# A change to a kernel

A Trainium2 kernel in Tile for eight cores. Each change is traced through the code before it is run; then its result is given, and at the end why.

## The inputs

From the reference program:

~~~python
D_MODEL = 2048
BATCH = 1
SEQ = 256
DEPTH = 1
PLE_DIM = 256
R_HEADS = 16
R_HEAD = 64
R_WIDTH = R_HEADS * R_HEAD
DECAY_LORA = 64
AAA_LORA = 64
GATE_LORA = 160
R_GN_EPS = 64e-5
RWKV_COLS = 3 * R_WIDTH + DECAY_LORA + AAA_LORA + GATE_LORA
M_HEADS = 8
M_QK = 64
M_V = 128
M_WIDTH = M_HEADS * M_V
CONV_K = 4
CHUNK = 128
M_NORM_EPS = 1e-6
MLSTM_COLS = 2 * M_HEADS * M_QK + 2 * M_WIDTH + 2 * M_HEADS
GATE_COLS = 2 * D_MODEL
IN_COLS = RWKV_COLS + MLSTM_COLS + GATE_COLS
N_GROUPS = 4
EXPERTS_PER_GROUP = 8
N_EXPERTS = N_GROUPS * EXPERTS_PER_GROUP
TOP_K = 2
D_EXPERT = 512
MOE_BLOCK = 128
LN_EPS = 1e-5
ALPHA = (2 * DEPTH) ** 0.25
BETA = (8 * DEPTH) ** -0.25
kernel_name = 'hybrid_rwkv7_mlstm_hmoe_block'
F32 = jnp.float32
~~~

The reference program's inputs, by name, type and shape, before any split over the cores:

~~~text
x: bfloat16 [1, 256, 2048]
p: bfloat16 [1, 1, 256, 256]
w_in: bfloat16 [1, 2048, 10544]
mu_shift: bfloat16 [1, 3360]
w0: bfloat16 [1, 1024]
w_w2: bfloat16 [1, 64, 1024]
a0: bfloat16 [1, 1024]
w_a2: bfloat16 [1, 64, 1024]
w_g2: bfloat16 [1, 160, 1024]
k_k: bfloat16 [1, 1024]
k_a: bfloat16 [1, 1024]
r_k: bfloat16 [1, 16, 64]
lnx_w: bfloat16 [1, 1024]
lnx_b: bfloat16 [1, 1024]
conv_w: bfloat16 [1, 4, 1024]
conv_b: bfloat16 [1, 1024]
i_bias: bfloat16 [1, 8]
f_bias: bfloat16 [1, 8]
mh_w: bfloat16 [1, 1024]
b_gate: bfloat16 [1, 4096]
w_br: bfloat16 [1, 1024, 2048]
w_bm: bfloat16 [1, 1024, 2048]
w_out: bfloat16 [1, 2048, 2048]
ln1_w: bfloat16 [1, 2048]
ln1_b: bfloat16 [1, 2048]
w_rg: bfloat16 [1, 2048, 4]
b_rg: bfloat16 [1, 4]
w_re: bfloat16 [1, 2048, 32]
b_re: bfloat16 [1, 32]
w_gate: bfloat16 [1, 32, 2048, 512]
w_up: bfloat16 [1, 32, 2048, 512]
w_down: bfloat16 [1, 32, 512, 2048]
w_pg: bfloat16 [1, 2048, 2048]
w_ple: bfloat16 [1, 256, 2048]
ln2_w: bfloat16 [1, 2048]
ln2_b: bfloat16 [1, 2048]
~~~

## The kernel

This version passes the check below. Parts that the changes do not touch are left out, as marked.

~~~python
import math
import contextlib
import concourse.bass as bass
import concourse.tile as tile
from concourse import mybir
F32 = mybir.dt.float32
BF = mybir.dt.bfloat16
U8 = mybir.dt.uint8
I32 = mybir.dt.int32
ACT = mybir.ActivationFunctionType
ALU = mybir.AluOpType
AX = ("core_a", "core_b", "hbm")
RG = [list(range(8))]
ALPHA = 2.0 ** 0.25
CDEC = 0.5 * math.exp(-0.5)
CAP = 64
NR = 17
def input_shard_spec():
    return {
        "w_w2": (None, None, AX), "w_a2": (None, None, AX), "w_g2": (None, None, AX),
        "w0": (None, AX), "a0": (None, AX), "k_k": (None, AX), "k_a": (None, AX),
        "lnx_w": (None, AX), "lnx_b": (None, AX), "r_k": (None, AX, None),
        "i_bias": (None, AX), "f_bias": (None, AX), "mh_w": (None, AX),
        "w_br": (None, None, AX), "w_bm": (None, None, AX), "w_out": (None, None, AX),
        "w_pg": (None, None, AX), "w_ple": (None, None, AX),
        "w_gate": (None, AX, None, None), "w_up": (None, AX, None, None),
        "w_down": (None, AX, None, None),
    }
def kernel(tc, ins, outs):
    nc = tc.nc
    V, S, G, PE, SY = nc.vector, nc.scalar, nc.gpsimd, nc.tensor, nc.sync
# ... lines 32 to 36 left out
    with es:
        P = es.enter_context(tc.sbuf_pool(name="pers", bufs=1))
        RW = es.enter_context(tc.sbuf_pool(name="ring", bufs=11))
        PS = es.enter_context(tc.psum_pool(name="ps", bufs=4))
        QS = es.enter_context(tc.psum_pool(name="qs", bufs=2))
        GS = es.enter_context(tc.psum_pool(name="gs", bufs=2))
        esA = contextlib.ExitStack()
        W = esA.enter_context(tc.sbuf_pool(name="stage1", bufs=1))
        W2 = esA.enter_context(tc.sbuf_pool(name="stage1r", bufs=2))
        _n = [0]
        def ps(shape, dt=F32, pool=None):
            _n[0] += 1
            if pool is not None:
                return pool.tile(shape, dt, tag="q", name=f"ps{_n[0]}")
            return PS.tile(shape, dt, tag="ps", name=f"ps{_n[0]}")
        def sb(shape, dt, name, pool=P, tag=None):
            if tag:
                return pool.tile(shape, dt, name=name, tag=tag)
            return pool.tile(shape, dt, name=name)
        moe_ring = [None, 0]
        def ring(n=4096):
            _n[0] += 1
            if moe_ring[0] is not None:
                c = moe_ring[1]
                moe_ring[1] += 1
                if c in (10, 11, 22, 23):
                    return moe_ring[0].tile([128, n], BF, tag="w2", name=f"rw{_n[0]}")
            return RW.tile([128, n], BF, tag="w", name=f"rw{_n[0]}")
        def tt(out, a, b, op, eng=V):
            return eng.tensor_tensor(out=out, in0=a, in1=b, op=op)
        def ts(out, a, s1, s2, o0, o1=None, eng=V):
            if o1 is None:
                return eng.tensor_scalar(out=out, in0=a, scalar1=s1, scalar2=None, op0=o0)
            return eng.tensor_scalar(out=out, in0=a, scalar1=s1, scalar2=s2, op0=o0, op1=o1)
        def stt(out, a, s, b, o0, o1):
            return V.scalar_tensor_tensor(out=out, in0=a, scalar=s, in1=b, op0=o0, op1=o1)
        def act(out, in_, func, bias=None, scale=None):
            kw = {}
            if bias is not None:
                kw["bias"] = bias
            if scale is not None:
                kw["scale"] = scale
            return S.activation(out=out, in_=in_, func=func, **kw)
        def mm(out, lhsT, rhs, start, stop):
            PE.matmul(out, lhsT, rhs, start=start, stop=stop)
        nhalf = sb([128, 4], F32, "nhalf")
        V.memset(nhalf[:], -0.5)
        def rsqrt(name, out, x, n, eps, op=ALU.add, pool=None):
            xe = sb([128, n], F32, name + "xe", pool or W)
            ts(xe[:], x, eps, None, op)
            return tt(out, xe[:], nhalf[:, 0:n], ALU.pow, G)
# ... lines 88 to 124 left out
        def rowb(name, src, n):
            t = sb([128, n], BF, name)
            G.dma_start(out=t[:], in_=src.partition_broadcast(128))
            return t
# ... lines 129 to 131 left out
        def wcols(dst, col, n, q=4):
            for j in range(0, 16, q):
                SY.dma_start(out=dst[:, j:j + q, :], in_=w_in[0, j * 128:(j + q) * 128, ds(col, n)].rearrange("(j p) c -> p j c", p=128))
        LW = 288
# ... lines 136 to 219 left out
        msk = sb([128, 2, 128], U8, "msk", W)
        stt(msk[:, 0, :], xr[:], 1.0, ltm[:], ALU.is_equal, ALU.mult)
        ts(msk[:, 1, :], kx[:], 1.0, None, ALU.is_equal)
        stp = sb([128, 3, 128], BF, "stp", W)
        for q in range(3):
            ts(stp[:, q, :], kx[:], float(2 << (2 * q)), None, ALU.is_ge)
        for q in range(2):
            tt(stp[:, q, :], stp[:, q, :], stp[:, q + 1, :], ALU.subtract)
        MM0 = sb([128, 2, 2, 128], BF, "MM0", W)
        MT0 = sb([128, 2, 2, 128], BF, "MT0", W)
        V.tensor_copy(out=MM0[:].rearrange("p c h t -> p (c h) t"), in_=idn[:].unsqueeze(1).to_broadcast([128, 4, 128]))
        V.tensor_copy(out=MT0[:].rearrange("p c h t -> p (c h) t"), in_=idn[:].unsqueeze(1).to_broadcast([128, 4, 128]))
        ET = sb([128, 2, 3, 2, 128], BF, "ET", W)
        T3 = sb([128, 2, 3, 2, 128], BF, "T3", W)
        KR = sb([128, 2, 2, 2, 128], BF, "KR", W)
# ... lines 235 to 237 left out
        def busy(n, after):
            p = ps([128, 512], pool=QS)
            with tc.issue_after(after.ins):
                for _ in range(n):
                    mm(p[:], idn[:], wpl[:].rearrange("p a b -> p (a b)"), True, True)
        def proj(w, c0, n, pool=None, after=None):
            if after is not None:
                with tc.issue_after(after.ins):
                    return proj(w, c0, n, pool)
            p = ps([n, 256], pool=pool)
            for j in range(16):
                wj = w[j // 8][:, j % 8, c0:c0 + n] if isinstance(w, list) else w[:, j, c0:c0 + n]
                last_mm[0] = PE.matmul(p[:], wj, xT[:, j, :], start=j == 0, stop=j == 15)
            return p
        def shift(name, p, mu, om_, n, odt=F32):
            rot = name in ("wa", "g1", "g2")
            zp = sb([n, 257], F32, name + "zp", W2, tag="zp")
            V.memset(zp[:, 0:1], 0.0)
            act(zp[:, 1:257], p, ACT.Copy, scale=mu)
            z = sb([n, 256], odt, name + "z", W2 if rot else W, tag="zt" if rot else None)
            stt(z[:], p, om_, zp[:, 0:256], ALU.mult, ALU.add)
            return z
        def shifti(name, p, i, odt=F32):
            return shift(name, p[:], cols[:, i:i + 1], omu[:, i:i + 1], 128, odt)
# ... lines 262 to 304 left out
        Q = sb([128, 257], F32, "Q", W)
# ... lines 306 to 320 left out
        kk = sb([128, 256], F32, "kk", W, tag="t_kk")
        stt(kk[:], zk[:], cols[:, 7:8], rn[:], ALU.mult, ALU.mult)
        bb = sb([128, 256], F32, "bb", W, tag="t_bb")
        tt(bb[:], kk[:], av[:], ALU.mult)
# ... lines 325 to 328 left out
        def c2(a):
            return a.rearrange("p (c t) -> p c t", c=2)
        LT = [sb([128, 2, 128], BF, f"LT{c}", W) for c in range(2)]
        for c in range(2):
            sl = slice(c * 128, (c + 1) * 128)
            for h in range(2):
                hs = slice(64 * h, 64 * h + 64)
                tt(KR[hs, c, 0, h, :], kk[hs, sl], ep[hs, c, 0:128], ALU.mult)
            last_v = tt(Bn[:, sl], bb[:, sl], en[:, c, :], ALU.mult)
            pls = ps([128, 2, 128], pool=QS)
            pl = ps([128, 2, 128])
            mm(pls[:].rearrange("p a b -> p (a b)"), Bn[:, sl], KR[:, c, 0].rearrange("p a b -> p (a b)"), True, True)
            for h in range(2):
                last_l = PE.matmul(pl[:, h, :], KR[:, c, 0, h, :], Bn[:, sl], start=True, stop=True)
            act(LT[c][:], pls[:], ACT.Copy)
            V.copy_predicated(out=MM0[:, c], mask=msk[:, 0, :].unsqueeze(1).to_broadcast([128, 2, 128]), data=pl[:])
# ... lines 345 to 348 left out
        MM = [MM0[:, c] for c in range(2)]
        MT = [MT0[:, c] for c in range(2)]
# ... lines 351 to 411 left out
        for h in range(2):
            hs = slice(64 * h, 64 * h + 64)
            tt(KR[hs, :, 1, h, :], c2(zr[hs, :]), ep[hs, :, 1:129], ALU.mult, G)
        zv = shifti("v", proj(wv, 0, 128, GS, last_l), 2, BF)
# ... lines 416 to 420 left out
        BK = sb([128, 2, 128], BF, "BK", W)
# ... lines 422 to 425 left out
        for c in range(2):
            sl = slice(c * 128, (c + 1) * 128)
            for q0, n, lhs, r in ((0, 1, Bn, KR[:, c, 1].rearrange("p b t -> p (b t)")), (1, 2, Kn, KR[:, c].rearrange("p a b t -> p (a b t)"))):
                p = ps([128, n, 2, 128], pool=QS)
                mm(p[:].rearrange("p a b t -> p (a b t)"), lhs[:, sl], r, True, True)
                if c == 0:
                    for a in range(n):
# ... lines 433 to 451 left out
        for c in range(2):
            p = ps([128, 2, 64])
            for h in range(2):
                hs = slice(64 * h, 64 * h + 64)
                if c == 1:
                    mm(p[:, h, :], KR[:, 1, 0, h, :], Ssb[:], True, False)
# ... lines 458 to 463 left out
            U = sb([128, 2, 64], BF, f"U{c}", W)
            act(U[:], p[:], ACT.Copy)
            if c == 0:
                p = ps([128, 64])
                for h in range(2):
                    hs = slice(64 * h, 64 * h + 64)
                    mm(p[hs, :], BK[:, 1, hs], vT[:, 0, hs], True, False)
                    mm(p[hs, :], BK[:, 0, hs], U[:, h, :], False, True)
                ts(Ssb[:], p[:], sdec[:], None, ALU.mult)
            yp = ps([128, 2, 64])
            for h in range(2):
                hs = slice(64 * h, 64 * h + 64)
                if c == 1:
                    mm(yp[:, h, :], KR[:, 1, 1, h, :], Ssb[:], True, False)
# ... lines 478 to 501 left out
        lf = ea
        stt(lf[:], zf[:], 0.0, ea[:], ALU.min, ALU.subtract)
        Fc = sb([1, 256], F32, "Fc", W)
        V.tensor_tensor_scan(out=Fc[:], data0=ones[0:1, :], data1=lf[:], initial=0.0, op0=ALU.mult, op1=ALU.add)
        rows = sb([1, 3, 256], F32, "rows", W)
        tt(rows[:, 0, :], irow[:], Fc[:], ALU.subtract)
        V.tensor_tensor_scan(out=rows[:, 1, :], data0=ones[0:1, :], data1=rows[:, 0, :], initial=-3.0e38, op0=ALU.mult, op1=ALU.max)
        tt(rows[:, 2, :], Fc[:], rows[:, 1, :], ALU.add)
# ... lines 510 to 520 left out
        act(ct[:], ca[:], ACT.Tanh, scale=0.5)
        stt(ct[:], ct[:], 1.0, ca[:], ALU.add, ALU.mult)
        mq = sb([64, 256], BF, "mq", W)
        mk_ = sb([64, 256], BF, "mk_", W)
# ... lines 525 to 535 left out
        for t in range(2):
# ... lines 537 to 547 left out
            for h in range(2):
                stt(yn[:, h, :], yp[:, h, :], mv[:, h, 0:1], lw_h[:, h, :], ALU.subtract, ALU.mult)
            yb = sb([128, 2, 64], BF, f"yb{t}", W)
            for h in range(2):
                stt(yb[:, h, :], yn[:, h, :], rs[:, h:h + 1], bv_h[:, h, :], ALU.mult, ALU.add)
            p = ps([128, 128], BF)
            PE.transpose(p[:], yb[:].rearrange("p a b -> p (a b)"), idn[:])
# ... lines 555 to 562 left out
        def bcast(i, every, mine, **kw):
            n = cc.remote_dma_broadcast_einops(every, mine, remote_sem=cc.sems[i], **kw)
            sent = nc.cur_bb.bb.instructions[-1]
            cc.wait_inc(cc.sems[i], n, acquire=[every])
            return sent
# ... lines 568 to 580 left out
        for t in range(2):
            stt(om[:, t, :], om[:, t, :], 1.0, mhh[:], ALU.add, ALU.mult)
        pM = ps([128, 256], pool=QS)
        pc = ps([128, 2, 2], pool=QS)
# ... lines 585 to 599 left out
        ST = sb([128, 3, 128], BF, "ST", W)
# ... lines 601 to 614 left out
        for t in range(2):
            st = sb([128, 6], F32, f"mst{t}", W)
            V.bn_stats(out=st[:], in_=pn_[:, t, 0:128])
            V.bn_aggr(out=mv[:, t, :], in_=st[:])
        stt(den[:, 0, :], den[:, 1, :], 1e-6, mv[:, :, 1], ALU.mult, ALU.add)
        with tc.issue_after(sent_y):
            rsqrt("rm", den[:, 1, :], den[:, 0, :], 2, 1e-37, ALU.max)
        hm = sb([128, 2, 128], F32, "hm", W)
        yb = sb([128, 2, 128], BF, "ymb", W)
        for t in range(2):
            stt(hm[:, t, :], pn_[:, t, 0:128], mv[:, t, 0:1], om[:, t, :], ALU.subtract, ALU.mult)
        for t in range(2):
            ts(yb[:, t, :], hm[:, t, :], den[:, 1, t:t + 1], None, ALU.mult)
# ... lines 628 to 639 left out
        W = es.enter_context(tc.sbuf_pool(name="stage2", bufs=1, reuse_waits="tile"))
# ... lines 641 to 643 left out
        for t in range(2):
            p = ps([128, 2, 128])
            for j in range(2):
                for c in range(8):
                    with tc.issue_after(ym_t.ins):
                        mm(p[:, j, :], wb[:, 0, c, 128 * j:128 * j + 128], yra[t][:, c, :], c == 0, c == 7)
            stt(u1[:, t], gt[:, 0, :, t * 128:(t + 1) * 128], 1.0, p[:], ALU.add, ALU.mult)
        for t in range(2):
            p = ps([128, 2, 128])
            for j in range(2):
                for c in range(8):
                    last_mix = PE.matmul(p[:, j, :], wb[:, 1, c, 128 * j:128 * j + 128], yma[:, c, t * 128:(t + 1) * 128], start=c == 0, stop=c == 7)
            stt(u2[:, t], gt[:, 1, :, t * 128:(t + 1) * 128], 1.0, p[:], ALU.add, ALU.mult)
            last_mt = tt(mixT[t][:], u1[:, t], u2[:, t], ALU.add)
            bcast(3 + t, mal[:, t], mixT[t][:], repeat="R p a t -> S p R a t")
        x1m = [sb([128, 134], F32, f"x1m{t}", W) for t in range(2)]
        for t in range(2):
# ... lines 661 to 664 left out
            xq = x1m[t][:, 0:128].bitcast(BF)
            stt(xq, p[:], 0.5, xc[:, t, :], ALU.mult, ALU.add)
            V.bn_stats(out=x1m[t][:, 128:134], in_=xq)
            bcast(5 + t, x1a[:, t], x1m[t][:], repeat="R p f -> S p R f")
# ... lines 669 to 729 left out
        OH = sb([128, 2, 4, CAP], BF, "OH", W)
        OHw = sb([128, 2, 4, CAP], BF, "OHw", W)
        OHT = sb([128, 2, 256], BF, "OHT", W)
# ... lines 733 to 742 left out
        def ple(t, a):
            for j in range(16):
                mm(pple[a][:, t * 128:(t + 1) * 128], wpg[:, j, a * 128:(a + 1) * 128], x1T[:, j, t * 128:(t + 1) * 128], j == 0, j == 15)
        prt = ps([128, 2, NR], pool=QS)
        prk = ps([128, 2, 4], pool=QS)
        for t in range(2):
# ... lines 749 to 761 left out
            with tc.issue_after(last_cp.ins):
                ts(xh[:, t, :].rearrange("p (a b) -> p a b", a=8), x1a[:, t, :, 0:128].bitcast(BF), mv[:, t, 0:1], l1r[:, t:t + 1], ALU.subtract, ALU.mult)
            stt(lg[:, t, :], rcc[:, 1, :], mv[:, t, 0:1], prt[:, t, :], ALU.mult, ALU.add)
            stt(lg[:, t, :], lg[:, t, :], l1r[:, t:t + 1], rcc[:, 0, :], ALU.mult, ALU.add)
            V.tensor_reduce(out=gm[:, t:t + 1], in_=lg[:, t, 0:4], axis=mybir.AxisListType.X, op=ALU.max)
            V.max(out=t8[:, t, :], in_=lg[:, t, 4:12])
            tt(gsel[:, t:t + 1], lg[:, t, 16:17], gm[:, t:t + 1], ALU.is_ge)
            last_mo = stt(mo[:, t, :], lg[:, t, 12:16], t8[:, t, 1:2], gsel[:, t:t + 1].to_broadcast([128, 4]), ALU.is_ge, ALU.mult)
            ts(rk[:, t], mo[:, t], -4096.0, 4096.0, ALU.mult, ALU.add)
        for t in range(2):
# ... lines 772 to 781 left out
        lw1 = sb([128, 2, 2, 256], BF, "lw1", W)
        lw2 = sb([128, 2, 2, 256], BF, "lw2", W)
        with tc.issue_after(pow_l.ins):
            for dst, names in ((lw1, ("ln1_w", "ln1_b")), (lw2, ("ln2_w", "ln2_b"))):
                for q, nm in enumerate(names):
                    for g in range(4):
# ... lines 788 to 812 left out
        flg = sb([1, 1], I32, "flg", W)
        stt(cnt[:, 0:4], pcn[:], CAP + 0.5, bits[:], ALU.is_gt, ALU.mult)
        ts(cnt[:, 4:8], pcn[:], 128.5, 16.0, ALU.is_gt, ALU.mult)
        tt(cnt[:, 0:4], cnt[:, 0:4], cnt[:, 4:8], ALU.add)
        V.tensor_reduce(out=cnt[:, 8:9], in_=cnt[:, 0:4], axis=mybir.AxisListType.X, op=ALU.add)
        V.tensor_copy(out=flg[:], in_=cnt[:, 8:9])
        c4 = sb([128, 2, 8], F32, "c4", W)
        ge = sb([128, 2, 4], F32, "ge", W)
        tt(ge[:], lg[:, :, 0:4], gm[:].unsqueeze(2).to_broadcast([128, 2, 4]), ALU.subtract)
        act(ge[:], ge[:], ACT.Exp)
        el = sb([128, 2, 5], F32, "el", W)
        tt(el[:, :, 0:4], lg[:, :, 12:16], t8[:, :, 0:1].to_broadcast([128, 2, 4]), ALU.subtract)
        tt(el[:, :, 4:5], t8[:, :, 1:2], t8[:, :, 0:1], ALU.subtract)
        act(el[:], el[:], ACT.Exp)
        V.tensor_reduce(out=c4[:, :, 0:1], in_=ge[:], axis=mybir.AxisListType.X, op=ALU.add)
        stt(c4[:, :, 1:2], el[:, :, 4:5], 1.0, c4[:, :, 0:1], ALU.add, ALU.mult)
        ts(c4[:, :, 1:2], c4[:, :, 1:2], 2.0, None, ALU.mult)
        V.reciprocal(out=c4[:, :, 2:3], in_=c4[:, :, 1:2])
        tt(own[:], el[:, :, 0:4], c4[:, :, 2:3].to_broadcast([128, 2, 4]), ALU.mult)
        for t in range(2):
            tt(OHw[:, t], OH[:, t], own[:, t, :].unsqueeze(2).to_broadcast([128, 4, CAP]), ALU.mult)
        late.close()
        def onehots():
            for pr in range(2):
                p = ps([128, 2, 128], BF, pool=QS)
                for t in range(2):
                    PE.transpose(p[:, t, :], OHw[:, t, 2 * pr:2 * pr + 2, :].rearrange("p a b -> p (a b)"), idn[:])
                S.copy(out=OHT[:, pr, :], in_=p[:].rearrange("p a b -> p (a b)"))
        ET_ = mybir.EngineType
        CE = (ET_.PE, ET_.Activation, ET_.DVE)
        def onehot(dst, e, s0, n):
            for t in range(2):
                tt(dst[:, t, :], iot2[:, s0:s0 + n], rk[:, t, e:e + 1].to_broadcast([128, n]), ALU.is_equal)
        H2 = sb([128, 4, 4, 64], BF, "H2o", W)
        ho = sb([128, 2, 256], BF, "ho", W)
        OH2T = sb([128, 4, 256], BF, "OH2T", W)
        povf = sb([128, 2, 8, 256], BF, "povf", W)
        with tc.issue_after(sent_ym):
            G.memset(povf[:].rearrange("p a b c -> p (a b c)"), 0.0)
        def swish(h_, gate, up, w):
            th_ = sb([128, 512], F32, "tho", W, tag="xo")
            act(th_[:, 0:w], gate, ACT.Tanh, scale=0.5)
            stt(th_[:, 0:w], th_[:, 0:w], 1.0, gate, ALU.add, ALU.mult)
            tt(h_, th_[:, 0:w], up, ALU.mult)
        def flip(dst, h_, n):
            p = ps([128, 4, n], BF, pool=QS)
            for f in range(4):
                PE.transpose(p[:, f, :], h_[:, f * 128:(f + 1) * 128], idn[0:n, 0:n])
            S.copy(out=dst, in_=p[:])
        def weighted(oh, e, dst, n):
            for t in range(2):
                tt(oh[:, t, :], oh[:, t, :], own[:, t, e:e + 1].to_broadcast([128, n]), ALU.mult)
            p = ps([128, 256], pool=GS)
            for r0 in range(0, 128, n):
                for t in range(2):
                    mm(p[r0:r0 + n, t * 128:(t + 1) * 128], oh[:, t, :], idn[:], True, True)
            V.tensor_copy(out=dst, in_=p[:])
        def over(e, wts):
            xo = sb([128, 16, 64], BF, f"xo{e}", W, tag="xo")
            for h in range(2):
                p = ps([128, 8, 64], pool=QS)
                for jj in range(8):
                    j = 8 * h + jj
                    for t in range(2):
                        mm(p[:, jj, :], xh[:, t, j * 128:(j + 1) * 128], oh4[:, t, e, :], t == 0, t == 1)
                if h:
                    for jj in range(8):
                        j = 8 + jj
                        act(xo[:, j, :], p[:, jj, :], ACT.Identity, bias=l1[:, 1, j:j + 1], scale=l1[:, 0, j:j + 1])
                else:
                    tt(xo[:, 0:8, :], p[:], l1[:, 0, 0:8].unsqueeze(2).to_broadcast([128, 8, 64]), ALU.mult)
                    tt(xo[:, 0:8, :], xo[:, 0:8, :], l1[:, 1, 0:8].unsqueeze(2).to_broadcast([128, 8, 64]), ALU.add)
            pg = [ps([128, 256], pool=GS) for _ in range(2)]
            for q in range(2):
                for j in range(16):
                    for h in range(2):
                        mm(pg[q][64 * h:64 * h + 64, :], xo[:, j, :], wts[q][j // 8][:, j % 8, 256 * h:256 * h + 256], j == 0, j == 15)
            swish(ho[:, e % 2, :], pg[0][:], pg[1][:], 256)
        def over_down(e, dh, wd):
            if dh == 0:
                p = ps([128, 2, 2, 64], BF, pool=QS)
                for b in range(2):
                    PE.transpose(p[:, b].rearrange("p a s -> p (a s)"), ho[:, e % 2, b * 128:(b + 1) * 128], idn[:])
                S.copy(out=H2[:, e].rearrange("p (a b) s -> p a b s", a=2), in_=p[:].rearrange("p b a s -> p a b s"))
            y2 = sb([128, 512], BF, f"y2{e}{dh}", W, tag=f"y2{dh}")
            py = ps([128, 512], pool=QS)
            for f in range(4):
                for n in range(2):
                    mm(py[64 * n:64 * n + 64, :], H2[:, e, f, :], wd[:, f, n * 512:(n + 1) * 512], f == 0, f == 3)
            V.tensor_copy(out=y2[:, 0:256], in_=py[:, 0:256])
            S.copy(out=y2[:, 256:512], in_=py[:, 256:512])
            for i2 in (0, 2, 1, 3):
                hs = slice(64 * (i2 // 2), 64 * (i2 // 2) + 64)
                p = ps([128, 2, 256], pool=GS if i2 % 2 else QS)
                o = povf[:, dh, 2 * i2:2 * i2 + 2, :]
                for a in range(2):
                    i = 2 * (i2 % 2) + a
                    if i2 % 2:
                        mm(p[:, a, :], idn[:], o[:, a, :], True, False)
                    mm(p[:, a, :], y2[hs, i * 128:(i + 1) * 128], OH2T[hs, e, :], i2 % 2 == 0, True)
                if i2 % 2:
                    S.copy(out=o, in_=p[:])
                else:
                    tt(o, p[:], o, ALU.add)
        flag = nc.values_load(flg[0:1, 0:1], engines=CE, min_val=0, max_val=79)
        most = nc.values_load(flg[0:1, 0:1], engines=CE + (ET_.Pool,), min_val=0, max_val=79)
        pall = sb([128, 2, 8, 8, 32], BF, "pall", tag="A")
        fin = sb([128, 8, 2, 256], BF, "fin", tag="B")
        plea = sb([128, 8, 2, 32], BF, "plea")
        blk2 = contextlib.ExitStack()
        cc = blk2.enter_context(tc.collective(replica_groups=RG, sems=5, shared_outs=[pall[:], fin[:], plea[:]]))
        H = [sb([128, 4, CAP], BF, f"H{e}", W) for e in range(4)]
        oh4 = sb([128, 2, 4, 64], BF, "oh4", W)
        def over_onehots():
            ohw4 = sb([128, 2, 4, 64], BF, "ohw4", W, tag="own2")
            for t in range(2):
                with tc.issue_after(last_xs.ins):
                    tt(oh4[:, t], iot2[:, 64:128].unsqueeze(1).to_broadcast([128, 4, 64]), rk[:, t].unsqueeze(2).to_broadcast([128, 4, 64]), ALU.is_equal)
                tt(ohw4[:, t], oh4[:, t], own[:, t, :].unsqueeze(2).to_broadcast([128, 4, 64]), ALU.mult)
            for e in range(4):
                p = ps([128, 256], pool=GS)
                for r0 in (0, 64):
                    for t in range(2):
                        with tc.issue_after(last_gu[0].ins):
                            mm(p[r0:r0 + 64, t * 128:(t + 1) * 128], ohw4[:, t, e, :], idn[:], True, True)
                S.copy(out=OH2T[:, e, :], in_=p[:])
        def load_gu(e, nm):
            res = []
            for h in range(2):
                r_ = ring()[:].rearrange("p (j c) -> p j c", c=512)
                for j in range(8):
                    SY.dma_start(out=r_[:, j, :], in_=ins[nm][0, e, (8 * h + j) * 128:(8 * h + j + 1) * 128, :])
                res.append(r_)
            return res
        def swiglu(dst, pg, name, n):
            th_ = sb([128, 4, n], F32, name, W, tag=name)
            act(th_[:], pg[:, 0], ACT.Tanh, scale=0.5)
            stt(th_[:], th_[:], 1.0, pg[:, 0], ALU.add, ALU.mult)
            tt(dst, th_[:], pg[:, 1], ALU.mult)
        last_gu = [None]
        def gate_up(e):
            wts = [load_gu(e, "w_gate"), load_gu(e, "w_up")]
            def run(dst, x, name):
                pg = ps([128, 2, 4, CAP])
                for q in range(2):
                    for f in range(4):
                        for j in range(16):
                            last_gu[0] = PE.matmul(pg[:, q, f, :], wts[q][j // 8][:, j % 8, f * 128:(f + 1) * 128], x(j), start=j == 0, stop=j == 15)
                swiglu(dst, pg, name, CAP)
            run(H[e][:], lambda j: XsT[:, j, e * CAP:(e + 1) * CAP], "sth")
            if e == 0:
                with tc.issue_after(last_gu[0].ins):
                    onehots()
                over_onehots()
            with tc.issue_after(last_gu[0].ins), tc.If((flag & (1 << e)) > 0):
                over(e, wts)
        Y = sb([128, 2, 2048], BF, "Y", W, tag="x1T")
        def load_down(e, dh):
            r_ = ring()[:].rearrange("p (f c) -> p f c", c=1024)
            for n in range(2):
                for f in range(4):
                    SY.dma_start(out=r_[:, f, n * 512:(n + 1) * 512], in_=ins["w_down"][0, e, f * 128:(f + 1) * 128, dh * 1024 + n * 512:dh * 1024 + (n + 1) * 512])
            return r_
        def loads(pr, dh):
            return [load_down(2 * pr + i, dh) for i in range(2)]
        def down(pr, dh, wd):
            for n in range(2):
                py = ps([128, 512])
                for f in range(4):
                    for i in range(2):
                        mm(py[64 * i:64 * i + 64, :], H[2 * pr + i][:, f, :], wd[i][:, f, n * 512:(n + 1) * 512], f == 0, f == 3)
                (V.tensor_copy if n else S.copy)(out=Y[:, pr, dh * 1024 + n * 512:dh * 1024 + (n + 1) * 512], in_=py[:])
        def down_over(pr, dhs, wds):
            with tc.If((flag & (3 << 2 * pr)) > 0):
                for i in range(2):
                    with tc.If((flag & (1 << 2 * pr + i)) > 0):
                        for dh in dhs:
                            over_down(2 * pr + i, dh, wds[dh][i])
        def rest():
            n = 128
            xo = [sb([128, 8, n], BF, f"xo3{h}", W, tag=f"u{h + 1}") for h in range(2)]
            w3 = sb([128, 4, 512], BF, "w3", tag="gt")[:]
            for e in range(4):
                oh = sb([128, 2, n], BF, f"oh3{e}", W, tag="mixT0")
                onehot(oh, e, 128, n)
                for j0 in range(0, 16, 4):
                    p = ps([128, 4, n], pool=QS)
                    for jj in range(4):
                        j = j0 + jj
                        for t in range(2):
                            mm(p[:, jj, :], xh[:, t, j * 128:(j + 1) * 128], oh[:, t, :], t == 0, t == 1)
                    for jj in range(4):
                        j = j0 + jj
                        act(xo[j // 8][:, j % 8, :], p[:, jj, :], ACT.Identity, bias=l1[:, 1, j:j + 1], scale=l1[:, 0, j:j + 1])
                pg = [ps([128, 512], pool=QS) for _ in range(2)]
                for q, nm in enumerate(("w_gate", "w_up")):
                    for j0 in range(0, 16, 4):
                        G.dma_start(out=w3, in_=ins[nm][0, e, j0 * 128:(j0 + 4) * 128, :].rearrange("(j p) c -> p j c", p=128))
                        for j in range(4):
                            mm(pg[q][:], xo[(j0 + j) // 8][:, (j0 + j) % 8, :], w3[:, j, :], j0 + j == 0, j0 + j == 15)
                h_ = sb([128, 512], BF, f"h3{e}", W, tag="y20")
                swish(h_[:], pg[0][:], pg[1][:], 512)
                H3 = sb([128, 4, n], BF, f"H3{e}", W, tag="H3")
                flip(H3[:], h_, n)
                OH3T = sb([128, 256], BF, f"OH3T{e}", W, tag="mixT1")
                weighted(oh, e, OH3T[:], n)
                for dh in range(2):
                    for q in range(2):
                        G.dma_start(out=w3, in_=ins["w_down"][0, e, :, dh * 1024 + q * 512:dh * 1024 + (q + 1) * 512].rearrange("(f p) c -> p f c", p=128))
                        py = ps([128, 512], pool=QS)
                        for f in range(4):
                            mm(py[:], H3[:, f, :], w3[:, f, :], f == 0, f == 3)
                        y3 = sb([128, 512], BF, f"y3{e}{dh}{q}", W, tag="oh3y")
                        S.copy(out=y3[:], in_=py[:])
                        for i2 in range(2):
                            p = ps([128, 2, 256], pool=QS)
                            for a in range(2):
                                i = 2 * i2 + a
                                mm(p[:, a, :], y3[:, i * 128:(i + 1) * 128], OH3T[:], True, True)
                            o = povf[:, dh, 4 * q + 2 * i2:4 * q + 2 * i2 + 2, :]
                            tt(o, p[:], o, ALU.add)
        gate_up(0)
        gate_up(1)
        plem = sb([128, 8, 2, 32], BF, "plem", W)
        mrx = sb([128, 2, 2, 128], F32, "mrx", W, tag="u1")
        mrb = sb([128, 2, 256], F32, "mrb", W, tag="u2")
        p = ps([128, 2, 256], pool=QS)
        for t in range(2):
            with tc.issue_after(last_xs.ins):
                V.tensor_copy(out=mrx[:, 0, t, :], in_=mv[:, t, 0:1].to_broadcast([128, 128]))
                V.tensor_copy(out=mrx[:, 1, t, :], in_=l1r[:, t:t + 1].to_broadcast([128, 128]))
        for q in range(2):
            for t in range(2):
                mm(p[:, q, t * 128:(t + 1) * 128], mrx[:, q, t, :], idf[:], True, True)
        S.copy(out=mrb[:], in_=p[:])
        for a in range(2):
            sg = sgs[a]
            stt(sg[:], mrb[:, 0, :], pgb[:, a, 0:1], sg[:], ALU.mult, ALU.add)
            tt(sg[:], sg[:], mrb[:, 1, :], ALU.mult)
            act(sg[:], sg[:], ACT.Tanh, bias=pgb[:, a, 1:2], scale=0.5)
            stt(plem[:, :, a, :], sg[:].rearrange("p (s t) -> p s t", s=8), 1.0, pls2[:, a].rearrange("p (s t) -> p s t", s=8), ALU.add, ALU.mult)
        bcast(0, plea[:], plem[:], rearrange="R p S a t -> S p R a t")
        own2 = sb([128, 2, 256], BF, "own2", W, tag="own2")
        with tc.issue_after(last_xs.ins):
            V.memset(own2[:], 0.0)
        for t in range(2):
            V.tensor_copy(out=own2[:, t, t * 128:(t + 1) * 128], in_=idn[:])
        sel = sb([128, 2, 32], BF, "sel", W)
        V.tensor_copy(out=sel[:], in_=own2[:, :, ds(pid_v * 32, 32)])
        base = sb([128, 512], F32, "base", tag="xc")
        p = ps([128, 512], pool=QS)
        for dh in range(2):
            for g in range(4):
                c = (dh * 4 + g) * 256
                for t in range(2):
                    mm(p[32 * g:32 * g + 32, dh * 256:dh * 256 + 256], sel[:, t, :], xh[:, t, c:c + 256], t == 0, t == 1)
        stt(base[:], p[:], ALPHA, lw1[:, 0].rearrange("p a b -> p (a b)"), ALU.mult, ALU.mult)
        stt(base[:], lw1[:, 1].rearrange("p a b -> p (a b)"), ALPHA, base[:], ALU.mult, ALU.add)
        wd = [loads(0, dh) for dh in range(2)]
        for dh in range(2):
            down(0, dh, wd[dh])
        down_over(0, (0, 1), wd)
        gate_up(2)
        with tc.If(most > 15):
            rest()
        gate_up(3)
        part = sb([128, 2, 8, 8, 32], BF, "part", W, tag="xh")
        pT = [ps([128, 256], pool=QS) for _ in range(2)]
        acc = sb([128, 512], F32, "acc", W)
        st2 = sb([128, 2, 6], F32, "st2", W)
        wd = [loads(1, dh) for dh in range(2)]
        for dh in range(2):
            down(1, dh, wd[dh])
            down_over(1, (dh,), wd)
            for i2 in range(4):
                pc_ = ps([128, 2, 256])
                for a in range(2):
                    i = 8 * dh + 2 * i2 + a
                    mm(pc_[:, a, :], idn[:], povf[:, dh, 2 * i2 + a, :], True, False)
                    for pr in range(2):
                        last_c = PE.matmul(pc_[:, a, :], Y[:, pr, i * 128:(i + 1) * 128], OHT[:, pr, :], start=False, stop=pr == 1)
                o = part[:, dh, :, 2 * i2:2 * i2 + 2, :]
                (V.tensor_copy if i2 % 2 else S.copy)(out=o, in_=pc_[:].rearrange("p a (s t) -> p s a t", s=8))
            bcast(1 + dh, pall[:, dh], part[:, dh], rearrange="R p S a t -> S p R a t")
        for dh in range(2):
            for a in range(2):
                for r in range(9):
                    with tc.issue_after(last_c.ins):
                        for g in range(4):
                            i = 2 * g + a
                            if r == 0:
                                src = plea[:, 4 * dh + g, a, :]
                            else:
                                src = pall[:, dh, r - 1, i, :]
                            mm(pT[dh][32 * g:32 * g + 32, a * 128:a * 128 + 128], src, idn[:], r == 0, r == 8)
            sl = slice(dh * 256, dh * 256 + 256)
            tt(acc[:, sl], pT[dh][:], base[:, sl], ALU.add)
            V.bn_stats(out=st2[:, dh, :], in_=acc[:, sl])
        mg = sb([128, 4], F32, "mg", W)
        V.bn_aggr(out=mg[:, 0:2], in_=st2[:].rearrange("p a b -> p (a b)"))
        stt(mg[:, 1:2], mg[:, 0:1], mg[:, 0:1], mg[:, 1:2], ALU.mult, ALU.add)
        grp = sb([128, 4, 32], F32, "grp")
        for g in range(4):
            for q in range(4):
                V.tensor_scalar(out=grp[32 * g:32 * g + 32, q, :], in0=idf[32 * g:32 * g + 32, 32 * g:32 * g + 32], scalar1=0.25, scalar2=None, op0=ALU.mult)
        p = ps([128, 2], pool=QS)
        mm(p[:], grp[:].rearrange("p a b -> p (a b)"), mg[:, 0:2], True, True)
        ms = sb([128, 4], F32, "ms", W)
        V.tensor_copy(out=ms[:, 0:2], in_=p[:])
        stt(ms[:, 2:3], ms[:, 0:1], ms[:, 0:1], ms[:, 1:2], ALU.mult, ALU.subtract)
        ts(ms[:, 2:3], ms[:, 2:3], -1.0, 0.0, ALU.mult, ALU.max)
        rsqrt("l2r", ms[:, 3:4], ms[:, 2:3], 1, 1e-5, pool=W)
        o1 = sb([128, 512], BF, "o1", W, tag="sg0")
        o2 = sb([128, 2, 256], BF, "o2", W, tag="sg1")
        for dh in range(2):
            sl = slice(dh * 256, dh * 256 + 256)
            ts(o1[:, sl], acc[:, sl], ms[:, 0:1], ms[:, 3:4], ALU.subtract, ALU.mult)
            tt(o1[:, sl], o1[:, sl], lw2[:, 0, dh, :], ALU.mult)
            tt(o2[:, dh, :], o1[:, sl], lw2[:, 1, dh, :], ALU.add)
            bcast(3 + dh, fin[:, :, dh, :], o2[:, dh, :], repeat="R p f -> S p R f")
            for g in range(4):
                SY.dma_start(out=outs[0][0, :, dh * 1024 + g * 256:dh * 1024 + (g + 1) * 256].rearrange("(r t) c -> t r c", r=8), in_=fin[32 * g:32 * g + 32, :, dh, :])
        blk2.close()
        if len(outs) > 1:
            dbg = outs[1]
            SY.dma_start(out=dbg[0:128, 0:128], in_=yTr[0][:])
            SY.dma_start(out=dbg[0:128, 128:256], in_=yTr[1][:])
            SY.dma_start(out=dbg[0:128, 256:512], in_=yTm[:])
            for t in range(2):
                for j in range(2):
                    SY.dma_start(out=dbg[128:256, j * 256 + t * 128:j * 256 + t * 128 + 128], in_=mixT[t][:, j, :])
            SY.dma_start(out=dbg[256:384, 0:4096], in_=x1T[:].rearrange("p a t -> p (a t)"))
            SY.dma_start(out=dbg[384:512, 0:4096], in_=pall[:].rearrange("p a b c d -> p (a b c d)"))
~~~

## The check

Each version is built for the chip and then run in the instruction-level simulator with its race detector on. The run must end, and the outputs must be finite and agree with the reference within bounds. A version can fail by a data race, a semaphore race, a deadlock, NaN or inf, wrong values, a read of memory that it has not written, or a refusal by the build. The simulator fills memory that was never written with NaN and refuses most reads of bytes that still belong to an earlier tile. Tile gives a tile its slot at its first write; tiles of one tag take their slots in the order in which the code first writes them, while other ready work may be reordered; a deadlock over slots is found when the kernel is built.

## Change 1, to the kernel above

~~~diff
--- before.py
+++ after.py
@@ -1012,7 +1012,7 @@
                             mm(pg[q][:], xo[(j0 + j) // 8][:, (j0 + j) % 8, :], w3[:, j, :], j0 + j == 0, j0 + j == 15)
                 h_ = sb([128, 512], BF, f"h3{e}", W, tag="y20")
                 swish(h_[:], pg[0][:], pg[1][:], 512)
-                H3 = sb([128, 4, n], BF, f"H3{e}", W, tag="H3")
+                H3 = sb([128, 4, n], BF, f"H3{e}", W, tag="y21")
                 flip(H3[:], h_, n)
                 OH3T = sb([128, 256], BF, f"OH3T{e}", W, tag="mixT1")
                 weighted(oh, e, OH3T[:], n)
@@ -1073,9 +1073,9 @@
             down(0, dh, wd[dh])
         down_over(0, (0, 1), wd)
         gate_up(2)
+        gate_up(3)
         with tc.If(most > 15):
             rest()
-        gate_up(3)
         part = sb([128, 2, 8, 8, 32], BF, "part", W, tag="xh")
         pT = [ps([128, 256], pool=QS) for _ in range(2)]
         acc = sb([128, 512], F32, "acc", W)
@@ -1126,9 +1126,10 @@
         o2 = sb([128, 2, 256], BF, "o2", W, tag="sg1")
         for dh in range(2):
             sl = slice(dh * 256, dh * 256 + 256)
-            ts(o1[:, sl], acc[:, sl], ms[:, 0:1], ms[:, 3:4], ALU.subtract, ALU.mult)
-            tt(o1[:, sl], o1[:, sl], lw2[:, 0, dh, :], ALU.mult)
-            tt(o2[:, dh, :], o1[:, sl], lw2[:, 1, dh, :], ALU.add)
+            stt(o1[:, sl], acc[:, sl], ms[:, 0:1], lw2[:, 0, dh, :], ALU.subtract, ALU.mult)
+        for dh in range(2):
+            sl = slice(dh * 256, dh * 256 + 256)
+            stt(o2[:, dh, :], o1[:, sl], ms[:, 3:4], lw2[:, 1, dh, :], ALU.mult, ALU.add)
             bcast(3 + dh, fin[:, :, dh, :], o2[:, dh, :], repeat="R p f -> S p R f")
             for g in range(4):
                 SY.dma_start(out=outs[0][0, :, dh * 1024 + g * 256:dh * 1024 + (g + 1) * 256].rearrange("(r t) c -> t r c", r=8), in_=fin[32 * g:32 * g + 32, :, dh, :])
~~~

### Trace

1. The diff, in its order.
 - Hunk 1: the tag of the tile `H3` in `rest()` goes from "H3" to "y21". The shape [128,4,128] BF stays.
 - Hunk 2: `gate_up(3)` moves ahead of `with tc.If(most > 15): rest()`. It touches ring tiles, PS/QS/GS banks, `H[3]`, tag "xo" and `ho[:, 1]`.
 - Hunk 3: the final normalisation becomes two `stt` calls in two loops. It touches `o1` (tag sg0), `o2` (tag sg1), `acc`, `ms`, `lw2` and the two broadcasts 3 and 4.

2. Hunk 1, size. `H3` takes 4·128·2 = 1024 bytes per partition. `y2 = sb([128, 512], BF, ..., tag=f"y2{dh}")` with dh=1 also takes 1024, so the y21 slot does not grow. The list `H` holds a tile named "H3" with no tag, [128,4,64] BF, 512 bytes. If the default tag follows the name, the old code shared its slot with `rest()`; the new code separates them and that slot shrinks. Space does not rise either way.

3. Hunk 1, order on the y21 slot. First writes in code order: `over_down(0,1)` writes y201, `over_down(1,1)` writes y211, then `rest()` writes H30, H31, H32, H33, then `over_down(2,1)` and `over_down(3,1)` write y221 and y231. Could a holder wait on a later one? y211 is last read by the `mm(... y2[hs, ...] ...)` of its own call, before `rest()`. H30 is last read in `mm(py[:], H3[:, f, :], w3[:, f, :], ...)` at dh=1, q=1 of e=0; H31 is first written by `flip` at e=1, after that. Every holder's last read precedes the next holder's first write, so no cycle arises.

4. Hunk 1, inside one trip of e. `h_` sits on y20 and `flip` reads it while writing y21, two different slots. `y3` uses oh3y, so nothing else in `rest()` needs y21 while `H3` is live.

5. Hunk 2, the H3 name. With the move, `swiglu` writes `H[3]` first, and `down(1, ...)` reads it after `rest()`. Had the old tag stayed, H30 could have needed the slot of `H[3]` while still live. Hunk 1 removes exactly that sharing, so the move does not block on it.

6. Hunk 2, the ring. Calls counted from the first MoE load: gate_up(0) 0–3, gate_up(1) 4–7, `loads(0, ...)` 8–11, gate_up(2) 12–15, gate_up(3) 16–19, `loads(1, ...)` 20–23. `rest()` never calls `ring()`; it loads `w3` on tag gt through `G.dma_start`. The special counts 10, 11, 22, 23 still fall on the down loads. The line that sets `moe_ring[0]` is left out; the sequence is unchanged whichever value it has.

7. Hunk 2, shared state between `over(3)` and `rest()`. Tag "xo": xo3, then tho of `over(3)`, then four tho tiles of `rest()`. The `xo` tile is last read by the pg matmuls, before `swish` writes tho. Each `swish` finishes its tile before the next. `ho[:, 1]` was read by `over_down(1, ...)` in `down_over(0, ...)`, ahead of `over(3)`; `rest()` does not touch `ho`. `XsT`, `oh4`, `l1` and `xh` are only read in both. `part`, on tag xh, is written after both.

8. Hunk 2, `povf` and PSUM. `rest()` adds into `povf` after `down_over(0, ...)` and before `down_over(1, ...)`, as formerly; `gate_up(3)` does not touch it. In `rest()` the two `pg` tiles fill QS until `swish` ends, and `flip` asks for QS only then. `over(3)` finishes its QS and GS tiles inside its own If. `pT` gets its slots at its first matmul, after all of these.

9. Hunk 3, arithmetic. Old: ((acc − m)·r)·w + b. New: `stt(o1, acc, ms[:, 0:1], lw2[:, 0, dh, :], subtract, mult)` gives (acc − m)·w; the second gives o1·r + b. These are equal algebraically. `o1` in BF was rounded twice and is now rounded once; the Trainium skill gives VectorE an FP32 internal compute, so the relative error is not larger.

10. Hunk 3, legality and dependencies. Operands are [128,256], in SBUF, starting at partition 0, with [128,1] F32 scalars; the quadrant hazard in the Trainium skill's Vector engine page needs differing start quadrants. `ms[:, 3:4]` is written by `rsqrt` on G and read by the second `stt`; Tile tracks that write and emits the wait. The first `stt` reads only `ms[:, 0:1]`, written by `V.tensor_copy`. Does the second loop meet an unwritten half of `o1`? The first loop writes columns 0–255 and 256–511 before it. `o2[:, dh, :]` is written before `bcast(3 + dh, ...)` in the same trip, and that call still runs once per `dh`, so semaphores 3 and 4 keep their single uses.

11. Weighing. No fault was found. The riskiest new access is the write of H30 on the y21 slot inside `rest()`, closed by y211's last read in `over_down` within the earlier `down_over(0, (0, 1), wd)`. Next is `H[3]` living across `rest()`, closed by the retag. The forecast is a pass.

Verdict before the run: it passes the check (chance of passing: 91 in 100).

### Result

The version passed the check.

## Why change 1 passed

A near version deadlocked:

~~~text
concourse.bass_interp.DeadlockException: Deadlock detected!
Tile H30_3344 (needed by I-3238, BassTileConditionalBlock from kernel.py::1077) is waiting for a slot of tag 'H3' of pool 'stage2' (bufs=1); all of that tag's slots are held by H3_1752.
If the tiles on a line above must be live at the same time, raise bufs= for their tag or give some of them another tag.
Core 0, ins I-4023, BassTileConditionalBlock from kernel.py::986 deadlocked waiting for instruction I-3909, InstTensorTensor from kernel.py::66 to complete in instruction I-4023
[cut]
~~~

From that version to this one:

~~~diff
--- before.py
+++ after.py
@@ -1013,5 +1013,5 @@
                 h_ = sb([128, 512], BF, f"h3{e}", W, tag="y20")
                 swish(h_[:], pg[0][:], pg[1][:], 512)
-                H3 = sb([128, 4, n], BF, f"H3{e}", W, tag="H3")
+                H3 = sb([128, 4, n], BF, f"H3{e}", W, tag="y21")
                 flip(H3[:], h_, n)
                 OH3T = sb([128, 256], BF, f"OH3T{e}", W, tag="mixT1")
~~~

The easiest place to break was the slot of tag "H3". `H = [sb([128, 4, CAP], BF, f"H{e}", W) for e in range(4)]` gives its last tile the name H3 and no tag; the message lists H3_1752 as the holder of tag 'H3' of pool 'stage2' (bufs=1), so an untagged tile takes its name as its tag.

With `gate_up(3)` moved ahead of `rest()`, `run(H[e][:], ...)` writes `H[3]` first, and `down(1, dh, wd[dh])` reads it only after `rest()`. In the near version `rest()` still asked for tag "H3": H30_3344, needed by the conditional block, waited for a slot that `H[3]` could give up only after that block. The rule comes from the message: one slot, held by a tile that must outlive the block waiting for it.

`H3 = sb([128, 4, n], BF, f"H3{e}", W, tag="y21")` is the only differing line, and it takes `rest()` off that slot. The y21 slot is free there: the last `y2` of dh=1 before it is read out within `down_over(0, (0, 1), wd)`, and the next is written in `down_over(1, (dh,), wd)`.

Before the change, `rest()` ran ahead of `gate_up(3)`, so its tiles were done before `H[3]` was first written.

The reworked normalisation is the same algebra.

On a chip. No chip run of this version is shown, and a pass in the simulator leaves that open.

The trace in hindsight. The forecast was right. Step 5, resting on step 2's conditional about default tags and on step 3's order of y21, decided it: `H[3]` lives across `rest()`, and the retag removes the shared slot. The message confirms the default tag that step 2 left as an "if".

Step 7 is inexact in "`XsT`, `oh4`, `l1` and `xh` are only read in both": `rest()` reads `l1` and `xh` but neither `XsT` nor `oh4`, and `XsT` is read by `run` in `gate_up(3)`, not by `over(3)`. None of these writes any of the four, so the step's conclusion stands.

Step 6 left the line that sets `moe_ring[0]` open, and the pass does not print it. The pass settles the normalisation only for the simulated run.

To carry over. When a block is moved across the first write of a tile that is read after it, list every tag the block requests, default tags taken from tile names included, and check that none that has one slot (bufs=1) is held by a tile living across the block.
